# A change to a kernel

A Trainium2 kernel in raw Bass. Each change is traced through the code before it is run; then its result is given, and at the end why.

## The inputs

From the reference program:

~~~python
D_MODEL = 1024
BATCH = 1
SEQ = 256
DEPTH = 2
N_A_LAYERS = (DEPTH + 1) // 2
N_B_LAYERS = DEPTH - N_A_LAYERS
HEAD_DIM = 64
MEM_HEADS = 4
MEM_WIDTH = MEM_HEADS * HEAD_DIM
PRIMARY_WIDTH = D_MODEL - MEM_WIDTH
B_HEADS = PRIMARY_WIDTH // HEAD_DIM
CONV_CH = PRIMARY_WIDTH
CONV_WIDTH = 31
D_FF = 256 * ((8 * D_MODEL // 3 + 255) // 256)
MOBA_BLOCK = 256
MOBA_TOPK = 3
Q_CHUNK = 16
ROPE_THETA = 500000.0
ROPE_DIM = HEAD_DIM // 4
EPS = 1e-6
DEPTH_2 = 1
N_HEADS_A = 4
HEAD_DIM_A = 64
W_A = N_HEADS_A * 2 * HEAD_DIM_A
N_HEADS_B = 4
HEAD_DIM_B = D_MODEL // 8
W_B = N_HEADS_B * HEAD_DIM_B
CONV_W = 4
Q_BLOCK = 128
MLSTM_CHUNK = 64
N_IN = 4 * W_A + 5 * W_B + 2 * N_HEADS_B + 2 * D_MODEL
_drawn_inputs = setup_inputs
def setup_inputs(seed=0):
    out = dict(first_inputs(seed))
    for name, value in second_inputs(seed + 1).items():
        if name != "x":
            out[name + "_2"] = value
    return out
def setup_inputs(seed=0):
    import zlib
    import numpy as np
    out = dict(_drawn_inputs(seed))
    spreads = {}
    factors = {'ffn1_norm_g': 7.608,
     'mix_norm_g': 7.482,
     'mem_norm_g': 8.0,
     'mem_q_norm_g': 8.0,
     'mem_k_norm_g': 8.0,
     'ffn2_norm_g': 8.0,
     'a_ln_g': 48.816,
     'a_ln_b': 41.936,
     'kv_norm_g': 35.354,
     'k_norm_g': 35.449,
     'b_q_norm_g': 40.296,
     'norm_a_2': 197.76,
     'a_dw_bias': 8.0,
     'norm_pre_2': 8.0,
     'norm_post_2': 64.0,
     'b_if_2': 8.0,
     'conv_qk_2': 56.433,
     'lambda_qk_2': 8.0,
     'norm_b_2': 64.0,
     'w_a_2': 2.699,
     'w_b_2': 6.522}
    for name, (base, spread) in spreads.items():
        noise = np.random.default_rng([zlib.crc32(name.encode()), seed]).standard_normal(out[name].shape)
        drawn = base * np.exp(spread * noise) if base else spread * noise
        out[name] = __import__('jax').numpy.asarray(drawn.astype(out[name].dtype))
    for name, factor in factors.items():
        out[name] = (out[name] * factor).astype(out[name].dtype)
    return out
~~~

## The kernel

This version passes the check below. Parts that the changes do not touch are left out, as marked.

~~~python
from contextlib import ExitStack
import concourse.bass as bass
import numpy as np
from concourse import mybir
F32 = mybir.dt.float32
F32R = mybir.dt.float32r
BF16 = mybir.dt.bfloat16
I32 = mybir.dt.int32
ALU = mybir.AluOpType
ACT = mybir.ActivationFunctionType
AX = mybir.AxisListType.X
D = 1024
S = 256
FF = 2816
NEG = -1.0e30
EPS = 1e-6
NDG = 16
CONV_PE = (1, 3, 5)
CONV_DVE = (0, 2, 4)
SLOT = 1024
RAW, SPLIT, AHEAD = 7, 5, 4
def wide(ap, axis, n):
    v = ap.unsqueeze(axis)
    shape = list(v.shape)
    shape[axis] = n
    return v.broadcast_to(shape)
def rows128(row):
    return row.partition_broadcast(128)
class Program:
    def __init__(self, nc, ctx):
        self.nc, self.ctx = nc, ctx
        self.engines = {"pe": nc.tensor, "act": nc.scalar, "dve": nc.vector, "pool": nc.gpsimd, "sp": nc.sync}
        self.sems, self.counts = {}, {}
        self.seen = {e: {} for e in self.engines}
    def sem(self, name):
        if name not in self.sems:
            self.sems[name] = self.ctx.enter_context(self.nc.semaphore(name))
            self.counts[name] = 0
        return self.sems[name]
    def op(self, eng, fn, *waits, sem=None, by=1):
        self.wait(eng, *waits)
        name = f"{eng}_{sem}" if sem else f"{eng}_done"
        s = self.sem(name)
        self.counts[name] += by
        fn().then_inc(s, by)
        return (name, self.counts[name])
    def quiet(self, eng, fn, *waits):
        self.wait(eng, *waits)
        fn()
    def wait(self, eng, *waits):
        for w in waits:
            if w is None:
                continue
            name, n = w
            if self.seen[eng].get(name, 0) >= n:
                continue
            self.seen[eng][name] = n
            s = self.sems[name]
            self.engines[eng].wait_ge(s, n)
def program(nc, A, out, dbg=None):
    with ExitStack() as ctx:
        build(nc, ctx, A, out, dbg or {})
def build(nc, ctx, A, out, dbg):
    P = Program(nc, ctx)
    pe, act, dve, pool = nc.tensor, nc.scalar, nc.vector, nc.gpsimd
    def sb(name, shape, dt=F32, c=ctx):
        return c.enter_context(nc.sbuf_tensor(name, shape, dt))
    psum = ctx.enter_context(nc.psum_tensor("psum", [128, 8, 512], F32))
    bank = [psum[:, i, :] for i in range(8)]
    free = [[] for _ in range(8)]
    def V(fn, *w, sem=None):
        return P.op("dve", fn, *w, sem=sem)
    def C(fn, *w, sem=None):
        return P.op("act", fn, *w, sem=sem)
    def G(fn, *w, sem=None):
        return P.op("pool", fn, *w, sem=sem)
    def T(fn, *w, sem=None):
        return P.op("pe", fn, *w, sem=sem)
    def MM(o, l, r, start, stop, *w):
        P.quiet("pe", lambda: pe.matmul(o, l, r, start=start, stop=stop, skip_group_check=True), *w)
    def MMi(o, l, r, start, stop, *w):
        return T(lambda: pe.matmul(o, l, r, start=start, stop=stop, skip_group_check=True), *w)
    def take(b):
        P.wait("pe", *free[b])
        free[b] = []
# ... lines 86 to 94 left out
    xh = [sb(f"xh{i}", [128, 8, S], F32R) for i in range(2)]
    xl = [sb(f"xl{i}", [128, 8, S], F32R) for i in range(2)]
# ... lines 97 to 105 left out
    small = sb("small", [128, 320])
# ... lines 107 to 109 left out
    plan = []
    def slots_A(w, K, c0, n=256):
        for k in range(0, K, 4):
            plan.append((w, k, min(4, K - k), c0, n))
    def slots_B(w, K, c0, n):
        kk = SLOT // n
        for k in range(0, K, kk):
            plan.append((w, k, kk, c0, n))
    state = {"dma": 0, "split": 0, "used": 0}
    lo_done, hi_done, pe_done = [], [], []
    hooks = {}
    def at_slot(ahead, f):
        hooks.setdefault(state["used"] + ahead, []).append(f)
    def view(t, j, nk, n):
        return t[:, j, 0:nk * n].rearrange("p (k n) -> p k n", k=nk)
    loaded = []
    def load_weights(i):
        while state["dma"] <= min(i, len(plan) - 1):
            j = state["dma"]
            w, k0, nk, c0, n = plan[j]
            if j >= RAW:
                P.wait("sp", lo_done[j - RAW])
            src = w[k0 * 128:(k0 + nk) * 128, c0:c0 + n].rearrange("(k p) n -> p k n", p=128)
            dst = view(raw, j % RAW, nk, n)
            loaded.append(P.op("sp", lambda: nc.sync.dma_start(dst, src), sem=f"w{j % RAW}", by=16))
            state["dma"] += 1
    def split_to(i):
        while state["split"] <= min(i, len(plan) - 1):
# ... lines 138 to 144 left out
            th = C(lambda: act.copy(h, r), loaded[j], before, sem="hi")
            tl = V(lambda: dve.tensor_tensor(lo, r, h.bitcast(F32), ALU.subtract), th, before, sem="lo")
            hi_done.append(th)
            lo_done.append(tl)
            state["split"] += 1
            load_weights(j + RAW)
    class Slot:
        pass
    def next_slot(key):
        i = state["used"]
        for f in hooks.pop(i, []):
            f()
        assert plan[i][1:] == key, (plan[i], key)
        split_to(i + AHEAD)
        s = Slot()
        s.hi = view(whi, i % SPLIT, key[1], key[3])
        s.lo = view(wlo, i % SPLIT, key[1], key[3])
        s.th, s.tl = hi_done[i], lo_done[i]
        state["used"] += 1
        return s
    def lin_A(x, w, K, c0, b):
        take(b)
        for k0 in range(0, K, 4):
            m = min(4, K - k0)
            s = next_slot((k0, m, c0, 256))
            for k in range(m):
                kc = k0 + k
                for j in range(2):
                    o = bank[b][:, j * 256:(j + 1) * 256]
                    hi = s.hi[:, k, j * 128:(j + 1) * 128]
                    lo = s.lo[:, k, j * 128:(j + 1) * 128]
                    last = kc == K - 1 and j == 1
                    MM(o, hi, x[0][:, kc, :], kc == 0 and j == 0, False, s.th, x[2][kc][0])
                    MM(o, hi, x[1][:, kc, :], False, False, x[2][kc][1])
                    P.wait("pe", s.tl)
                    if k == m - 1 and j == 1:
                        t = T(lambda: pe.matmul(o, lo, x[0][:, kc, :], start=False, stop=last,
                                                skip_group_check=True), sem="w")
                    else:
                        MM(o, lo, x[0][:, kc, :], False, last)
            pe_done.append(t)
        return t
    def lin_B(x, w, K, c0, n, banks):
        kk = SLOT // n if n >= 64 else K
        for tt in range(2):
            for b in banks[tt]:
                take(b)
        for k0 in range(0, K, kk):
            s = next_slot((k0, kk, c0, n))
            P.wait("pe", s.th)
            for k in range(kk):
                kc = k0 + k
                P.wait("pe", x[2][kc][0], x[2][kc][1])
                for tt in range(2):
                    jobs = []
                    for xi, wi in ((0, 0), (1, 0), (0, 1)):
                        for j, b in enumerate(banks[tt]):
                            jobs.append((xi, wi, j, b))
                    for i, (xi, wi, j, b) in enumerate(jobs):
                        w0, w1 = j * 512, min(n, (j + 1) * 512)
                        o = bank[b][:, 0:w1 - w0]
                        l = x[xi][:, kc, tt * 128:(tt + 1) * 128]
                        r = (s.lo if wi else s.hi)[:, k, w0:w1]
                        st = kc == 0 and xi == 0 and wi == 0
                        sp_ = kc == K - 1 and wi == 1
                        if wi:
                            P.wait("pe", s.tl)
                        if k == kk - 1 and tt == 1 and i == len(jobs) - 1:
                            t = T(lambda o=o, l=l, r=r, sp_=sp_: pe.matmul(
                                o, l, r, start=False, stop=sp_, skip_group_check=True), sem="w")
                        else:
                            MM(o, l, r, st, sp_)
            pe_done.append(t)
            yield t
    def run(g):
        t = None
        for t in g:
            pass
        return t
    def load(dst, src, *w, slow=False, eng="sp"):
        n = state.setdefault("loads", 0)
        state["loads"] += 1
        q = nc.sync if eng == "sp" else nc.scalar
        return P.op(eng, lambda: q.dma_start(dst, src, allow_slow_non_contiguous=slow), *w, sem=f"l{n}", by=16)
    t = G(lambda: pool.memset(ident[:], 0.0))
    t_ident = G(lambda: pool.affine_select(out=ident[:], in_=ident[:], compare_op=ALU.not_equal, fill=1.0,
# ... lines 231 to 242 left out
    for tt in range(2):
# ... lines 244 to 253 left out
    row_free = [None, None]
    def rstd_of(ss, rs, n, t, width=1):
        t = G(lambda: pool.tensor_scalar(rs, ss, 1.0 / n, EPS, ALU.mult, ALU.add), t)
        return G(lambda: pool.tensor_tensor(rs, rs, mhalf[:, 0:width], ALU.pow), t)
# ... lines 258 to 277 left out
    def norm(b, ahead=(2, 3)):
        N = Norm()
        i = st_["n"] = st_.get("n", 0) + 1
        c0 = 4 * (i % 4)
# ... lines 282 to 301 left out
        def two():
            for tt in range(2):
                t = MMi(bank[b][:, 128 + tt * 128:256 + tt * 128], ones[:], diag[:, tt, :], True, True, N.td[tt])
            st_["dgfree"] = t
            N.t_row = C(lambda: act.copy(N.row, bank[b][:, 128:384]), t, row_free[N.i])
            free[b] = [N.t_row]
        at_slot(ahead[0], one)
        at_slot(ahead[1], two)
        return N
    def to_T(src_of, n_chunks, dst, d0, ready, banks, tt, skip=0):
        res = []
        for i, c in enumerate(range(0, n_chunks, 4)):
            m = min(4, n_chunks - c)
            b = banks[i % len(banks)]
            take(b)
            P.wait("pe", t_ident, *ready)
            for j in range(m):
                f = lambda b=b, j=j, c=c: pe.transpose(bank[b][:, j * 128:(j + 1) * 128], src_of(c + j), ident[:])
                if j == m - 1:
                    t = T(f)
                else:
                    P.quiet("pe", f)
            src = bank[b][:, 0:m * 128].rearrange("p (k n) -> p k n", k=m)
            oh = dst[0][:, d0 + c:d0 + c + m, tt * 128:(tt + 1) * 128]
            ol = dst[1][:, d0 + c:d0 + c + m, tt * 128:(tt + 1) * 128]
            th = C(lambda oh=oh, src=src: act.copy(oh, src), t)
            tl = V(lambda oh=oh, ol=ol, src=src: dve.tensor_tensor(ol, src, oh.bitcast(F32), ALU.subtract), th)
            free[b] = [th, tl]
            for k in range(m):
                dst[2][d0 + c + k] = [th, tl]
            res += [th, tl]
        last_T[0] = t
        return res
    last_T = [None]
    def from_rows(src, ready, g, tg, dst, banks, rs, xg, xfree):
        r = [None, None]
        for tt in range(2):
            c, t = rs[tt]
            r[tt] = V(lambda: dve.scalar_tensor_tensor(out=xg[:, tt, :], in0=src[:, tt, :], scalar=c, in1=g,
                                                       op0=ALU.mult, op1=ALU.mult), t, tg, ready, xfree)
        P.wait("act", xfree)
        for tt in range(2):
            to_T(lambda c: xg[:, tt, c * 128:(c + 1) * 128], 8, dst, 0, [r[tt]], banks[tt], tt)
        return last_T[0]
    def row_stats(src, ready, junk, jfree, c0):
        r = []
        for tt in range(2):
            s = small[:, c0 + 2 * tt:c0 + 2 * tt + 1]
            o = small[:, c0 + 2 * tt + 1:c0 + 2 * tt + 2]
            t = C(lambda: act.activation(junk[:, tt, :], src[:, tt, :], ACT.Square, accum_out=s), ready, jfree)
            r.append((o, rstd_of(s, o, D, t)))
        return r
# ... lines 354 to 396 left out
    def sqb_tmp(p):
        return htmp[:, p % 2, :]
    def head_rms(src, nh, c0, g, tg, dst, ready, sq):
        ss = small[:, c0:c0 + nh]
        rs = small[:, c0 + 16:c0 + 16 + nh]
        v = src.rearrange("p (h d) -> p h d", d=64)
        o = dst.rearrange("p (h d) -> p h d", d=64)
        q = sq.rearrange("p (h d) -> p h d", d=64)
        t = V(lambda: dve.tensor_tensor(q, v, v, ALU.mult), *ready)
        t = V(lambda: dve.reduce_sum(ss, q, AX), t)
        t = rstd_of(ss, rs, 64, t, nh)
        t = V(lambda: dve.tensor_tensor(o, v, wide(rs, 2, 64), ALU.mult), t)
        return V(lambda: dve.tensor_tensor(o, o, wide(g, 1, nh), ALU.mult), t, tg)
    def padded_T(src_of, n, dst, c0, tt, ready, b):
        take(b)
        P.wait("pe", t_ident, *ready)
        for j in range(n):
            t = T(lambda: pe.transpose(bank[b][:, j * 128:(j + 1) * 128], src_of(j), ident[:]))
        for e in range(2):
            q = slice(64 * e, 64 * e + 64)
            src = bank[b][q, 0:n * 128].rearrange("p (k n) -> p k n", k=n)
            o = dst[q, 2 * c0 + e:2 * (c0 + n):2, tt * 128:(tt + 1) * 128]
            t = C(lambda: act.copy(o, src), t)
        free[b] = [t]
        return t
    def plain_T(src_of, n, dst_of, ready, b, eng="act"):
        take(b)
        P.wait("pe", t_ident, *ready)
        for j in range(n):
            f = lambda j=j: pe.transpose(bank[b][:, j * 128:(j + 1) * 128], src_of(j), ident[:])
# ... lines 427 to 435 left out
        free[b] = [t]
        return t
    def attend(jobs, pbuf, ptbuf, att, sbase, banks, vbank):
        n = len(jobs)
        st = [dict() for _ in jobs]
        pf, ptf = [None] * 3, [None] * 2
        done = []
        def scores(i):
# ... lines 444 to 447 left out
            take(b + 1)
            P.wait("pe", *ready)
            ps = psum[:, b:b + 2, 0:kw]
            for h, (qT, kT, vv) in enumerate(heads):
# ... lines 452 to 514 left out
        for i in range(n + 2):
# ... lines 516 to 521 left out
            yield done[-1] if done else None
    def dump(name, ap, *w):
        if name in dbg:
            t = load(dbg[name], ap, *w)
            dumps.append(t)
            for e in ("dve", "act", "pe", "pool"):
                P.wait(e, t)
    dumps = []
    DA = {k: A[k] for k in A}
    def plan_ffn(which, l):
        for p in range(FF // 256):
            slots_A(DA[which + "_w_gate"][l], 8, p * 256)
            slots_A(DA[which + "_w_up"][l], 8, p * 256)
        for p in range(4):
            slots_A(DA[which + "_w_down"][l], 22, p * 256)
    ain = DA["a_w_in"][0]
    win = DA["w_in_2"][0]
# ... lines 539 to 548 left out
    plan_ffn("ffn1", 1)
    slots_B(DA["w_kv"], 8, 0, 768)
    slots_B(DA["b_w_in"][0], 8, 0, D)
    slots_B(DA["w_kv"], 8, 768, 768)
    for p in range(4):
        slots_A(DA["w_o"][1], 8, p * 256)
    plan_ffn("ffn2", 1)
    for c in range(4):
        slots_A(win, 8, 2048 + c * 256)
    plan.append((win, 0, 8, 4608, 8))
    for c in range(4):
        slots_A(win, 8, c * 256)
    slots_B(win, 8, 3072, 512)
    slots_B(win, 8, 1024, 512)
    for c0 in (1536, 3584, 4096):
        slots_B(win, 8, c0, 512)
    for c in range(8):
        slots_A(win, 8, 4616 + c * 256)
    for c in range(4):
        slots_A(DA["w_a_2"][0], 4, c * 256)
        slots_A(DA["w_b_2"][0], 4, c * 256)
    slots_B(DA["w_out_2"][0], 8, 0, D)
    LOWB = [[0, 1], [2, 3]]
    htmp = sb("htmp", [128, 2, 512])
    X0, X1 = (xh[0], xl[0], [[None, None]] * 8), (xh[1], xl[1], [[None, None]] * 8)
    X0, X1 = [(xh[i], xl[i], [[None, None] for _ in range(8)]) for i in range(2)]
    mm = ExitStack()
    mem = sb("memt", [128, 2, D], F32, mm)
    gn = sb("gnm", [128, D], F32, mm)
    st0 = ExitStack()
    xn = sb("xn", [128, 2, D], F32, st0)
    xg0 = mkv2[:].rearrange("p l t n -> p l (t n)")
    grow = sb("grow", [8, D], F32, st0)
    t_x = [load(xn[:, tt, :], A["x"][0, tt * 128:(tt + 1) * 128, :]) for tt in range(2)]
    gains = [A["ffn1_norm_g"][0:1], A["mix_norm_g"][0:1], A["ffn2_norm_g"][0:1],
             A["kv_norm_g"].rearrange("(a d) -> a d", a=1), A["ffn1_norm_g"][1:2], A["mix_norm_g"][1:2],
             A["ffn2_norm_g"][1:2], A["norm_pre_2"][0:1]]
    t_gr = [load(grow[i:i + 1, :], g, eng="act") for i, g in enumerate(gains)]
    load_weights(2)
    thg = []
    for i, nm in enumerate(("mem_q_norm_g", "mem_k_norm_g")):
# ... lines 590 to 597 left out
    free[4] = [t_gcol]
    for p in range(4):
        for tt in range(2):
# ... lines 601 to 606 left out
        free[p] = [t]
# ... lines 608 to 611 left out
    N = norm(5)
# ... lines 613 to 615 left out
    for e in ("act", "dve"):
        P.wait(e, h_done[3], ("pe_done", P.counts["pe_done"]))
    def run_ffn(which, l, x, N, targets):
        c = ExitStack()
        gh = sb(f"gh{which}{l}", [128, 22, S], F32R, c)
        gl = sb(f"gl{which}{l}", [128, 22, S], F32R, c)
        gr = sb(f"gr{which}{l}", [128, 2, 512], F32, c)
        pr = sb(f"pr{which}{l}", [128, 2, 512], F32, c)
        r = ffn(DA[which + "_w_gate"][l], DA[which + "_w_up"][l], DA[which + "_w_down"][l], x, N,
                (gh, gl, gr, pr), targets)
        c.close()
        return r
    rsm = []
    def mem_stats():
        rsm.extend(row_stats(mem, t_mem, xg0, None, 24))
    def mem_first():
        t = from_rows(mem, t_mem, gn[:], t_gn0, X1, [[4, 5], [6, 7]], rsm, xg0, None)
        rsm.append(load(gn[:], rows128(A["mem_norm_g"][1]), t))
    at_slot(12, mem_stats)
    at_slot(16, mem_first)
    x0_last = run_ffn("ffn1", 0, X0, N, [(1, X0, None)])
    N = norm(4)
# ... lines 638 to 662 left out
    def load_taps():
        take(7)
        P.wait("pe", t_ident, *tr_)
        for c in range(6):
            t = T(lambda: pe.transpose(bank[7][:, c * 34:(c + 1) * 34], rows[:, c * 128:(c + 1) * 128],
                                       ident[0:34, 0:34]))
        st_["taps"] = V(lambda: dve.tensor_copy(taps[:].rearrange("p a b -> p (a b)"), bank[7][:, 0:204]), t)
        free[7] = [st_["taps"]]
# ... lines 671 to 673 left out
    def diags(upto):
        while len(dgt) < min(upto, 31 * len(CONV_PE)):
            i = len(dgt)
            c, k = CONV_PE[i // 31], i % 31
            w = dgfree[i - NDG] if i >= NDG else None
            if i % 3 == 2:
                dgt.append(G(lambda: pool.tensor_scalar(dgs[:, i % NDG, :], ident[:], taps[:, c, k:k + 1], None,
                                                        ALU.mult), st_["taps"], w))
            else:
                dgt.append(C(lambda: act.activation(dgs[:, i % NDG, :], ident[:], ACT.Copy, scale=taps[:, c, k:k + 1]),
                             st_["taps"], w))
# ... lines 685 to 702 left out
    def conv_pe(cs, b):
        for c in cs:
# ... lines 705 to 715 left out
            yield
    def some(gen, n):
        for _ in range(n):
            next(gen, None)
# ... lines 720 to 723 left out
        ba, bg = (0, 1) if p % 2 == 0 else (2, 3)
        t1 = lin_A(X0, ain, 8, p * 256, ba)
        t2 = lin_A(X0, ain, 8, 768 + p * 256, bg)
# ... lines 727 to 732 left out
        free[bg] = [tr]
        ts = C(lambda: act.activation(s_, r, ACT.Sigmoid), tr, sgf[p % 2])
        ta = V(lambda: dve.tensor_tensor(r, b3(ba), wide(N.row, 1, 2), ALU.mult), ts, t1)
        free[ba] = [ta]
# ... lines 737 to 745 left out
    x0_last = tq
    tqs = []
    for tt in range(2):
# ... lines 749 to 753 left out
    def mem_kv(l, x, bk, each):
        for t in lin_B(x, DA["w_mem_kv"][l], 8, 0, 512, bk):
            each()
        for tt in range(2):
            b = bk[tt][0]
            t2 = C(lambda: act.copy(mkv[l][:, tt, :], bank[b][:]), t)
            free[b] = [t2]
            tmv[l].append(t2)
            t3 = head_rms(mkv[l][:, tt, 0:256], 4, 32 + 64 * tt, hg[:, 2 + l, :], thg[2 + l],
                          mkv[l][:, tt, 0:256], [t2], sq[:, tt, :])
            tmk[l].append(plain_T(lambda j: mkv[l][:, tt, j * 128:(j + 1) * 128], 2,
                                  kTm[l][:, :, tt * 128:(tt + 1) * 128], [t3], bk[tt][0]))
    mem_kv(0, X1, [[4], [5]], lambda: some(cd, 4))
    x1_last = pe_done[-1]
    some(cp, 8)
    some(cd, 10)
    P.wait("dve", x0_last)
    from_rows(mem, t_mem, gn[:], rsm[2], X0, LOWB, rsm, xg, None)
    some(cp, 8)
    def mem_jobs(l, qTp, ready, oc0):
        jobs = []
        for tt in range(2):
            for c in range(2):
                heads = []
                for h in range(2):
                    heads.append((lambda tt, c=c, h=h: qTp[:, 2 * c + h, tt * 128:(tt + 1) * 128],
                                  lambda kw, c=c: kTm[l][:, c, :],
                                  lambda k, c=c, h=h: mkv[l][:, k, 256 + (2 * c + h) * 64:256 + (2 * c + h + 1) * 64]))
                jobs.append((tt, False, heads, oc0 + c * 128, ready + tmk[l] + tmv[l]))
        return jobs
    tqT = []
    for tt in range(2):
# ... lines 786 to 794 left out
    XS = X1
    P.wait("act", x1_last)
    P.wait("dve", x1_last)
    for tt in range(2):
        to_T(lambda c: att[:, tt, c * 128:(c + 1) * 128], 2, XS, 6, [tatt], [tt], tt)
# ... lines 800 to 805 left out
    free[2] = [tm]
# ... lines 807 to 811 left out
        t2 = MMi(bank[3][:, 0:S], ln1[:], hcv[:, c, :], c == 0, c == 5, ts)
    next(gm)
    t2 = V(lambda: dve.tensor_scalar(stat[:, 1, :], bank[3][:, 0:S], EPS, None, ALU.add), t2)
    free[3] = [t2]
# ... lines 816 to 830 left out
    x0_last = pe_done[-1]
# ... lines 832 to 847 left out
    x1_last = pe_done[-1]
    N = norm(4)
# ... lines 850 to 852 left out
    for e in ("dve", "act"):
        P.wait(e, x1_last, ("act_done", P.counts["act_done"]) if e == "dve" else ("dve_done", P.counts["dve_done"]),
               *dumps)
    x0_last = run_ffn("ffn2", 0, X0, N, [(3, X1, x1_last), (4, X0, None)])
    N = norm(4)
# ... lines 858 to 872 left out
    x0_last = run_ffn("ffn1", 1, X0, N, [(5, X0, None)])
    N = norm(7)
# ... lines 875 to 879 left out
    for tt in range(2):
# ... lines 881 to 892 left out
    k0 = rd[:, :, 0, :]
# ... lines 894 to 899 left out
    def rope(x, tt, nh, tmp, t):
        v = x.rearrange("p (h d) -> p h d", d=64)
        x1, x2 = v[:, :, 0:8], v[:, :, 8:16]
        co = wide(cs[:, tt, 0, :], 1, nh)
        si = wide(cs[:, tt, 1, :], 1, nh)
        m = [tmp[:, i, :].rearrange("p (h d) -> p h d", d=8) for i in range(4)]
        for o, a, b in ((m[0], x1, co), (m[1], x2, si), (m[2], x2, co), (m[3], x1, si)):
            u = V(lambda: dve.tensor_tensor(o, a, b, ALU.mult), t, t_cs)
        V(lambda: dve.tensor_tensor(x1, m[0], m[1], ALU.subtract), u)
        return V(lambda: dve.tensor_tensor(x2, m[2], m[3], ALU.add), u)
# ... lines 910 to 921 left out
    tzq = G(lambda: pool.memset(qT[:], 0.0))
    def out_rows(dst, b, n, c, t, tc, eng):
        if eng == "act":
            u = C(lambda: act.activation(dst, bank[b][:, 0:n], ACT.Copy, scale=c), t, tc)
        else:
            u = V(lambda: dve.tensor_scalar(dst, bank[b][:, 0:n], c, None, ALU.mult), t, tc)
        free[b] = [u]
        return u
    BQ = [[0, 1], [2, 3]]
    BV = [[4, 5], [6, 0]]
    KB = [[4, 5], [6, 0]]
# ... lines 933 to 935 left out
    BQ = [[1, 2], [3, 4]]
# ... lines 937 to 939 left out
    for tt in range(2):
# ... lines 941 to 946 left out
    x0_last = t
    rp = [(out_rows(qn[:, tt, 0:512], BQ[tt][0], 512, N.col[tt], t, N.t_col, "act"),
           out_rows(qn[:, tt, 512:1024], BQ[tt][1], 512, N.col[tt], t, N.t_col, "dve")) for tt in range(2)]
    BV = [[5, 6], [7, 0]]
# ... lines 951 to 953 left out
    for tt in range(2):
# ... lines 955 to 959 left out
    for tt in range(2):
# ... lines 961 to 963 left out
        v2 = head_rms(qn[:, tt, 768:], 4, 44 + 64 * tt, hg[:, 1, :], thg[1], qn[:, tt, 768:], [w], sq[:, tt, 768:])
# ... lines 965 to 968 left out
    for tt in range(2):
# ... lines 970 to 977 left out
    for tt in range(2):
# ... lines 979 to 984 left out
    for tt in range(2):
# ... lines 986 to 990 left out
        jobs += [j for j in mem_jobs(1, qT[:, 12:16, :], [tqT[tt]], 768) if j[0] == tt]
    P.wait("act", x1_last)
    P.wait("dve", x1_last)
    ga_ = attend(jobs, pbuf, ptbuf, att, 160, [0, 2, 4, 6], 5)
    for n_, tatt in enumerate(ga_):
# ... lines 996 to 1002 left out
    x1_last = pe_done[-1]
    N = norm(6)
# ... lines 1005 to 1009 left out
    x0_last = run_ffn("ffn2", 1, X0, N, [(7, X0, None)])
    N = norm(4)
# ... lines 1012 to 1014 left out
    vb = sb("vb", [128, 2, 512], F32, mx)
    zob = sb("zob", [128, 3, 2, 512], F32, mx)
    qk = sb("qk", [128, 8, 3 + S], F32, mx)
    qkc = sb("qkc", [128, 8, S], F32, mx)
    aq = sb("aq", [128, 8, S], F32, mx)
    ak = sb("ak", [128, 4, S], F32, mx)
# ... lines 1021 to 1025 left out
    oa = sb("oa", [128, 2, 512], F32, mx)
    ob = sb("ob", [128, 2, 512], F32, mx)
# ... lines 1028 to 1031 left out
    ga_t = qk[:].rearrange("p a b -> p (a b)")[:, 0:2048].rearrange("p (a b) -> p a b", b=S)
    gb_t = aq
    nab = va
# ... lines 1035 to 1043 left out
    def load_ctap():
        take(5)
        P.wait("pe", t_crow)
        for c in range(8):
            t = T(lambda: pe.transpose(bank[5][:, c * 4:(c + 1) * 4], crow[:, c * 128:(c + 1) * 128], ident[0:4, 0:4]))
        st_["ctap"] = V(lambda: dve.tensor_copy(ctap[:].rearrange("p a b -> p (a b)"), bank[5][:, 0:32]), t)
        free[5] = [st_["ctap"]]
        st_["pf0"] = t
    at_slot(3, load_ctap)
    tcv4 = [None] * 8
    def conv4():
        for c2 in range(0, 8, 2):
            t = {}
            for k in range(4):
                for c in (c2, c2 + 1):
# ... lines 1059 to 1066 left out
                    yield
    def scaled(o, b, t, q=slice(0, 128)):
        return V(lambda: dve.tensor_tensor(o, bank[b][q, :].rearrange("p (a n) -> p a n", a=2),
                                           wide(N.row[q], 1, 2), ALU.mult), t, N.t_row)
# ... lines 1071 to 1086 left out
    lam_init = 0.8 - 0.6
# ... lines 1088 to 1090 left out
    s = next_slot((0, 8, 4608, 8))
    P.wait("pe", s.th, s.tl)
    for tt in range(2):
        b = 5 + tt
# ... lines 1095 to 1102 left out
        free[b] = [u]
# ... lines 1104 to 1116 left out
        free[b] = [u]
# ... lines 1118 to 1143 left out
    free[4] = [t]
# ... lines 1145 to 1148 left out
    for tt in range(2):
        u = V(lambda: dve.tensor_scalar(vb[:, tt, :], bank[5 + tt][:], N.col[tt], None, ALU.mult), t, N.t_col)
        free[5 + tt] = [u]
    t_vb = u
    t = run(lin_B(X0, win, 8, 1024, 512, [[4], [7]]))
    for tt, b in enumerate((4, 7)):
        u = V(lambda: dve.tensor_scalar(va[:, tt, :], bank[b][:], N.col[tt], None, ALU.mult), t, N.t_col)
        free[b] = [u]
    t_va = u
    tzo = []
    tgab = []
    def rest():
        for i, c0 in enumerate((1536, 3584, 4096)):
            for t in lin_B(X0, win, 8, c0, 512, [[6], [7]]):
                yield
            for tt in range(2):
                u = V(lambda: dve.tensor_scalar(zob[:, i, tt, :], bank[6 + tt][:], N.col[tt], None, ALU.mult), t)
                free[6 + tt] = [u]
            tzo.append(u)
        for c in range(8):
            b = 6 + c % 2
            t = lin_A(X0, win, 8, 4616 + c * 256, b)
            g_ = ga_t if c < 4 else gb_t
            u = scaled(g_[:, 2 * (c % 4):2 * (c % 4) + 2, :], b, t)
            free[b] = [u]
            tgab.append(u)
            yield
    rg = rest()
    st = [dict() for _ in range(8)]
    pf, ptf = [st_["pf0"]] * 3, [None] * 2
    toa = []
    def d_scores(i):
        tt, h = i // 4, i % 4
        kw = 128 * (tt + 1)
        b = 2 * (i % 2)
        take(b)
        take(b + 1)
        P.wait("pe", t_alib, t_identb, *taT)
        ps = psum[:, b:b + 2, 0:kw]
        for c in range(2):
            MM(ps[:, c, :], aq[:, 2 * h + c, tt * 128:(tt + 1) * 128], ak[:, h, 0:kw], True, False)
            t = MMi(ps[:, c, :], identb[:], alib[:, tt, h, 0:kw], False, True)
        col0 = 160 + 12 * (i % 3)
        mx_, nb, sm, rc = (small[:, col0 + 2 * q:col0 + 2 * q + 2] for q in range(4))
        t = V(lambda: dve.reduce_max(mx_, ps, AX), t, st[i - 3]["fin"] if i >= 3 else None)
        t = V(lambda: dve.tensor_scalar(nb, mx_, -0.125, None, ALU.mult), t)
        p = pbuf[:, i % 3, 0:2 * kw].rearrange("p (c k) -> p c k", c=2)
# ... lines 1196 to 1198 left out
        free[b] = free[b + 1] = [te]
# ... lines 1200 to 1205 left out
    def pv_turn(st, i):
        s = st[i]
        nk = s["kw"] // 128
        take(4)
        P.wait("pe", s["tp"])
        for k in range(nk):
            t = T(lambda: pe.transpose(bank[4][:, k * 128:(k + 1) * 128], s["p"][:, k * 128:(k + 1) * 128], ident[:]))
        pf[i % 3] = t
        s["pt"] = C(lambda: act.copy(ptbuf[:, i % 2, 0:nk * 128], bank[4][:, 0:nk * 128]), t, ptf[i % 2])
        free[4] = [s["pt"]]
    def pv_values(st, i, v, tv, b):
        h = i % 4
        s = st[i]
        nk = s["kw"] // 128
        take(b)
        P.wait("pe", s["pt"], tv)
        for k in range(nk):
            t = T(lambda: pe.matmul(bank[b][:, 0:128], ptbuf[:, i % 2, k * 128:(k + 1) * 128],
                                    v[:, k, h * 128:(h + 1) * 128], start=k == 0, stop=k == nk - 1,
                                    skip_group_check=True))
        ptf[i % 2] = t
        return t
# ... lines 1228 to 1241 left out
    for _ in diff():
        next(rg, None)
    dump("oa", oa[:], toa[-1])
    t_na = load(nab[:, 0, :], rows128(A["norm_a_2"][0]), toa[-1], eng="act")
    t_nb = load(nab[:, 1, :], rows128(A["norm_b_2"][0]), toa[-1], eng="act")
    st2 = [dict() for _ in range(8)]
    tob = []
    wdf = [None, None]
    def m_scores(i):
        tt, h = i // 4, i % 4
# ... lines 1252 to 1274 left out
        free[b] = [te, t]
# ... lines 1276 to 1281 left out
        st2[i].update(r=r, tr=t)
    def mlstm():
        for i in range(10):
            if i < 8:
                m_scores(i)
            if 0 <= i - 1 < 8:
                pv_turn(st2, i - 1)
            if 0 <= i - 2 < 8:
                j = i - 2
                t = pv_values(st2, j, vb, t_vb, 5)
                u = V(lambda: dve.tensor_scalar(ob[:, j // 4, (j % 4) * 128:(j % 4 + 1) * 128],
                                                bank[5][:, 0:128], st2[j]["r"], None, ALU.mult), t, st2[j]["tr"])
                free[5] = [u]
                st2[j]["fin"] = u
                tob.append(u)
            yield
    for _ in mlstm():
        next(rg, None)
    dump("ob", ob[:], tob[-1])
    for _ in rg:
        pass
    f1 = lambda i: zob[:, i].rearrange("p a b -> p (a b)")
    tsg = C(lambda: act.activation(f1(1), f1(1), ACT.Sigmoid), tzo[1])
    tsa = C(lambda: act.activation(f1(0), f1(0), ACT.Silu), tzo[0])
    tsb = C(lambda: act.activation(f1(2), f1(2), ACT.Silu), tzo[2])
    tgs = []
    for c in range(4):
        v = (ga_t if c < 2 else gb_t)[:, 4 * (c % 2):4 * (c % 2) + 4, :]
        tgs.append(C(lambda: act.activation(v, v, ACT.Sigmoid), tgab[2 * c + 1], tgab[2 * c]))
    sqs = qkc[:].rearrange("p a b -> p (a b)")
    def head128(x, z, ng, tng, mul, ready, tz_, c0):
        v = x.rearrange("p (g d) -> p g d", d=128)
        q = sqs[:, 0:1024].rearrange("p (g d) -> p g d", d=128)
        ss, r_ = small[:, c0:c0 + 8], small[:, c0 + 8:c0 + 16]
        t = V(lambda: dve.tensor_tensor(q, v, v, ALU.mult), *ready)
        t = V(lambda: dve.reduce_sum(ss, q, AX), t)
        t = rstd_of(ss, r_, 128, t, 8)
        if mul != 1.0:
            t = V(lambda: dve.tensor_scalar(r_, r_, mul, None, ALU.mult), t)
        t = V(lambda: dve.tensor_tensor(v, v, wide(r_, 2, 128), ALU.mult), t)
        v2 = x.rearrange("p (t n) -> p t n", t=2)
        t = V(lambda: dve.tensor_tensor(v2, v2, wide(ng, 1, 2), ALU.mult), t, tng)
        return V(lambda: dve.tensor_tensor(x, x, z, ALU.mult), t, tz_)
    flat = lambda a: a.rearrange("p a b -> p (a b)")
    toaf = head128(flat(oa[:]), f1(0), nab[:, 0, :], t_na, 1.0 - lam_init, toa, tsa, 200)
    t = V(lambda: dve.tensor_tensor(flat(ob[:]), flat(ob[:]), f1(1), ALU.mult), tsg, *tob)
    tobf = head128(flat(ob[:]), f1(2), nab[:, 1, :], t_nb, 1.0, [t], tsb, 216)
    dump("ya", oa[:], toaf)
    dump("yb", ob[:], tobf)
    P.wait("act", x1_last)
    P.wait("dve", x1_last)
    for tt in range(2):
        to_T(lambda c: oa[:, tt, c * 128:(c + 1) * 128], 4, X1, 0, [toaf], [2 * tt], tt)
    for tt in range(2):
        to_T(lambda c: ob[:, tt, c * 128:(c + 1) * 128], 4, X1, 4, [tobf], [2 * tt + 1], tt)
    YA = (xh[1], xl[1], X1[2])
    YB = (xh[1][:, 4:8, :], xl[1][:, 4:8, :], X1[2][4:8])
    x0_last = ("pe_w", P.counts["pe_w"])
    P.wait("act", x0_last)
    P.wait("dve", x0_last)
    gn = zob[:, 0].rearrange("p a b -> p (a b)")
    t_gn = load(gn, rows128(A["norm_post_2"][0]), toaf, eng="act")
    xrow = zob[:, 1:3].rearrange("p i a b -> p i (a b)")
    tsq = []
    for c in range(4):
        ba, bb = (4, 5) if c % 2 == 0 else (6, 7)
        t1 = lin_A(YA, DA["w_a_2"][0], 4, c * 256, ba)
        t2 = lin_A(YB, DA["w_b_2"][0], 4, c * 256, bb)
        oa_ = ga_t[:, 2 * c:2 * c + 2, :].rearrange("p a b -> p (a b)")
        ob_ = gb_t[:, 2 * c:2 * c + 2, :].rearrange("p a b -> p (a b)")
        u1 = V(lambda: dve.tensor_tensor(oa_, oa_, bank[ba][:], ALU.mult), t1, *tgs)
        free[ba] = [u1]
        u2 = V(lambda: dve.tensor_tensor(ob_, ob_, bank[bb][:], ALU.mult), t2)
        free[bb] = [u2]
        u = V(lambda: dve.tensor_tensor(oa_, oa_, ob_, ALU.add), u1, u2)
        oh = X0[0][:, 2 * c:2 * c + 2, :].rearrange("p a b -> p (a b)")
        ol = X0[1][:, 2 * c:2 * c + 2, :].rearrange("p a b -> p (a b)")
        th = C(lambda: act.copy(oh, oa_), u)
        tl = V(lambda: dve.tensor_tensor(ol, oa_, oh.bitcast(F32), ALU.subtract), th)
        X0[2][2 * c] = X0[2][2 * c + 1] = [th, tl]
    thr = []
    for tt in range(2):
        for j in range(2):
            b = 4 + 2 * tt + j
            take(b)
            P.wait("pe", *h_done)
            for c in range(4):
                t = T(lambda: pe.transpose(bank[b][:, c * 128:(c + 1) * 128],
                                           hT[:, 4 * j + c, tt * 128:(tt + 1) * 128], ident[:]))
            t = V(lambda: dve.tensor_copy(xrow[:, tt, j * 512:(j + 1) * 512], bank[b][:]), t, tobf)
            free[b] = [t]
            thr.append(t)
    t = run(lin_B(X0, DA["w_out_2"][0], 8, 0, D, LOWB))
    sqf = aq[:].rearrange("p a b -> p (a b)").rearrange("p (a b) -> p a b", b=D)
    fin = qkc[:].rearrange("p a b -> p (a b)").rearrange("p (a b) -> p a b", b=D)
    outs = []
    for tt in range(2):
        ps = psum[:, 2 * tt:2 * tt + 2, :].rearrange("p a b -> p (a b)")
        ss, rr = small[:, 240 + 2 * tt:241 + 2 * tt], small[:, 241 + 2 * tt:242 + 2 * tt]
        u = C(lambda: act.activation(sqf[:, tt, :], ps, ACT.Square, accum_out=ss), t)
        r_ = rstd_of(ss, rr, D, u)
        for j in range(2):
            q = slice(j * 512, (j + 1) * 512)
            v = V(lambda: dve.scalar_tensor_tensor(out=fin[:, tt, q], in0=ps[:, q], scalar=rr, in1=gn[:, q],
                                                   op0=ALU.mult, op1=ALU.mult), r_, t_gn)
            v = V(lambda: dve.tensor_tensor(fin[:, tt, q], fin[:, tt, q], xrow[:, tt, q], ALU.add), v)
            outs.append(load(out[0, tt * 128:(tt + 1) * 128, q], fin[:, tt, q], v))
    mx.close()
    P.wait("sp", *outs, *dumps)
    assert state["used"] == len(plan) and not hooks
_INS = ['x', 'mem', 'positions', 'ffn1_norm_g', 'ffn1_w_gate', 'ffn1_w_up', 'ffn1_w_down', 'mix_norm_g',
        'mem_norm_g', 'w_mem_kv', 'mem_q_norm_g', 'mem_k_norm_g', 'w_o', 'ffn2_norm_g', 'ffn2_w_gate',
        'ffn2_w_up', 'ffn2_w_down', 'a_w_in', 'a_dw_kernel', 'a_dw_bias', 'a_ln_g', 'a_ln_b', 'kv_norm_g',
        'w_kv', 'k_norm_g', 'b_w_in', 'b_q_norm_g', 'norm_pre_2', 'norm_post_2', 'w_in_2', 'b_if_2',
        'conv_qk_2', 'lambda_qk_2', 'norm_a_2', 'norm_b_2', 'w_a_2', 'w_b_2', 'w_out_2']
def kernel(**inputs):
    import numpy as _np
    import concourse.bacc as _bacc
    from concourse import mybir as _mybir
    from concourse.bass_utils import run_bass_kernel_spmd as _run
    nc = _bacc.Bacc("TRN2", target_bir_lowering=False, num_devices=1)
    arrays, args = {}, {}
    for name in _INS:
        a = _np.ascontiguousarray(inputs[name])
        arrays[f"in_{name}"] = a
        args[name] = nc.dram_tensor(f"in_{name}", a.shape, _mybir.dt.from_np(a.dtype), kind="ExternalInput").ap()
    out = nc.dram_tensor("out_0", (1, S, D), _mybir.dt.float32, kind="ExternalOutput").ap()
# ... lines 1409 to 1412 left out
~~~

## The check

Each version is built for the chip and then run in the instruction-level simulator with its race detector on. The run must end, and the outputs must be finite and agree with the reference within bounds. A version can fail by a data race, a semaphore race, a deadlock, NaN or inf, wrong values, a read of memory that it has not written, or a refusal by the build. The simulator fills memory that was never written with NaN and refuses most reads of bytes that still belong to an earlier tile. The race detector takes semaphore waits and drains, with what follows from them, as order. Queue order serves between TensorE's matmuls and transposes, except in the row-tile case below; on another engine it does not order a compute instruction's write after an earlier compute instruction's read, whatever the distance. It also counts as data races, when nothing orders them, two engines on one PSUM bank and 32-partition quadrant, reads included; two matmuls from different row tiles of one tiling mode into one bank and quadrant; and two Pool instructions in which different Q7 cores both read or both write the same 16 partitions, the cores being counted from each operand's start partition. A wait on an engine's compute instruction covers its earlier compute instructions. Most reads of SBUF or PSUM bytes last written under another tensor's name are refused, padding included.

## Change 1, to the kernel above

~~~diff
--- before.py
+++ after.py
@@ -163,6 +163,8 @@
         state["used"] += 1
         return s
     def lin_A(x, w, K, c0, b):
+        return run(lin_A_steps(x, w, K, c0, b))
+    def lin_A_steps(x, w, K, c0, b):
         take(b)
         for k0 in range(0, K, 4):
             m = min(4, K - k0)
@@ -183,13 +185,14 @@
                     else:
                         MM(o, lo, x[0][:, kc, :], False, last)
             pe_done.append(t)
-        return t
-    def lin_B(x, w, K, c0, n, banks):
+            yield t
+    tail_done = [[None, None], [None, None]]
+    def lin_B(x, w, K, c0, n, banks, tail=0):
         kk = SLOT // n if n >= 64 else K
         for tt in range(2):
             for b in banks[tt]:
                 take(b)
-        for k0 in range(0, K, kk):
+        for k0 in range(0, K - tail, kk):
             s = next_slot((k0, kk, c0, n))
             P.wait("pe", s.th)
             for k in range(kk):
@@ -216,6 +219,16 @@
                             MM(o, l, r, st, sp_)
             pe_done.append(t)
             yield t
+        ss = [next_slot((k, 1, c0, n)) for k in range(K - tail, K)]
+        for tt in range(2 if tail else 0):
+            for j, b in enumerate(banks[tt]):
+                w0, w1 = j * 512, (j + 1) * 512
+                for k, s in zip(range(K - tail, K), ss):
+                    l = [x[i][:, k, tt * 128:(tt + 1) * 128] for i in range(2)]
+                    MM(bank[b][:], l[0], s.hi[:, 0, w0:w1], False, False, s.th, x[2][k][0])
+                    MM(bank[b][:], l[1], s.hi[:, 0, w0:w1], False, False, x[2][k][1])
+                    t = MMi(bank[b][:], l[0], s.lo[:, 0, w0:w1], False, k == K - 1, s.tl)
+                tail_done[tt][j] = t
     def run(g):
         t = None
         for t in g:
@@ -564,9 +577,9 @@
         slots_B(win, 8, c0, 512)
     for c in range(8):
         slots_A(win, 8, 4616 + c * 256)
-    for c in range(4):
-        slots_A(DA["w_a_2"][0], 4, c * 256)
-        slots_A(DA["w_b_2"][0], 4, c * 256)
+    for nm in ("w_a_2", "w_b_2"):
+        for c in range(4):
+            slots_A(DA[nm][0], 4, c * 256)
     slots_B(DA["w_out_2"][0], 8, 0, D)
     LOWB = [[0, 1], [2, 3]]
     htmp = sb("htmp", [128, 2, 512])
@@ -1167,12 +1180,12 @@
             tzo.append(u)
         for c in range(8):
             b = 6 + c % 2
-            t = lin_A(X0, win, 8, 4616 + c * 256, b)
+            for t in lin_A_steps(X0, win, 8, 4616 + c * 256, b):
+                yield
             g_ = ga_t if c < 4 else gb_t
             u = scaled(g_[:, 2 * (c % 4):2 * (c % 4) + 2, :], b, t)
             free[b] = [u]
             tgab.append(u)
-            yield
     rg = rest()
     st = [dict() for _ in range(8)]
     pf, ptf = [st_["pf0"]] * 3, [None] * 2
@@ -1295,71 +1308,56 @@
                 st2[j]["fin"] = u
                 tob.append(u)
             yield
-    for _ in mlstm():
+    f1 = lambda i: zob[:, i].rearrange("p a b -> p (a b)")
+    flat = lambda a: a.rearrange("p a b -> p (a b)")
+    tsg = C(lambda: act.activation(f1(1), f1(1), ACT.Sigmoid), tzo[1])
+    tsa = C(lambda: act.activation(f1(0), f1(0), ACT.Silu), tzo[0])
+    def head128(x, z, ng, tng, mul, ready, tz_, c0, scratch, res):
+        v = x.rearrange("p (g d) -> p g d", d=128)
+        q = scratch.rearrange("p (g d) -> p g d", d=128)
+        ss, r_ = small[:, c0:c0 + 8], small[:, c0 + 8:c0 + 16]
+        t = V(lambda: dve.tensor_tensor(q, v, v, ALU.mult), *ready)
+        yield
+        t = V(lambda: dve.reduce_sum(ss, q, AX), t)
+        t = rstd_of(ss, r_, 128, t, 8)
+        yield
+        if mul != 1.0:
+            t = V(lambda: dve.tensor_scalar(r_, r_, mul, None, ALU.mult), t)
+        t = V(lambda: dve.tensor_tensor(v, v, wide(r_, 2, 128), ALU.mult), t)
+        yield
+        v2 = x.rearrange("p (t n) -> p t n", t=2)
+        t = V(lambda: dve.tensor_tensor(v2, v2, wide(ng, 1, 2), ALU.mult), t, tng)
+        yield
+        res.append(V(lambda: dve.tensor_tensor(x, x, z, ALU.mult), t, tz_))
+    toaf, tobf = [], []
+    def ya_steps():
+        yield from head128(flat(oa[:]), f1(0), nab[:, 0, :], t_na, 1.0 - lam_init, toa, tsa, 200,
+                           flat(aq)[:, 0:1024], toaf)
+        dump("ya", oa[:], toaf[0])
+        P.wait("act", x1_last)
+        P.wait("dve", x1_last)
+        for tt in range(2):
+            yield
+            to_T(lambda c: oa[:, tt, c * 128:(c + 1) * 128], 4, X1, 0, [toaf[0]], [3], tt)
+    ya = ya_steps()
+    for i, _ in enumerate(mlstm()):
         next(rg, None)
+        if i > 0:
+            next(ya, None)
+            next(rg, None)
+    some(ya, 9)
     dump("ob", ob[:], tob[-1])
     for _ in rg:
         pass
-    f1 = lambda i: zob[:, i].rearrange("p a b -> p (a b)")
-    tsg = C(lambda: act.activation(f1(1), f1(1), ACT.Sigmoid), tzo[1])
-    tsa = C(lambda: act.activation(f1(0), f1(0), ACT.Silu), tzo[0])
     tsb = C(lambda: act.activation(f1(2), f1(2), ACT.Silu), tzo[2])
+    t = V(lambda: dve.tensor_tensor(flat(ob[:]), flat(ob[:]), f1(1), ALU.mult), tsg, *tob)
+    run(head128(flat(ob[:]), f1(2), nab[:, 1, :], t_nb, 1.0, [t], tsb, 216, flat(qkc[:])[:, 0:1024], tobf))
+    dump("yb", ob[:], tobf[0])
     tgs = []
     for c in range(4):
         v = (ga_t if c < 2 else gb_t)[:, 4 * (c % 2):4 * (c % 2) + 4, :]
         tgs.append(C(lambda: act.activation(v, v, ACT.Sigmoid), tgab[2 * c + 1], tgab[2 * c]))
-    sqs = qkc[:].rearrange("p a b -> p (a b)")
-    def head128(x, z, ng, tng, mul, ready, tz_, c0):
-        v = x.rearrange("p (g d) -> p g d", d=128)
-        q = sqs[:, 0:1024].rearrange("p (g d) -> p g d", d=128)
-        ss, r_ = small[:, c0:c0 + 8], small[:, c0 + 8:c0 + 16]
-        t = V(lambda: dve.tensor_tensor(q, v, v, ALU.mult), *ready)
-        t = V(lambda: dve.reduce_sum(ss, q, AX), t)
-        t = rstd_of(ss, r_, 128, t, 8)
-        if mul != 1.0:
-            t = V(lambda: dve.tensor_scalar(r_, r_, mul, None, ALU.mult), t)
-        t = V(lambda: dve.tensor_tensor(v, v, wide(r_, 2, 128), ALU.mult), t)
-        v2 = x.rearrange("p (t n) -> p t n", t=2)
-        t = V(lambda: dve.tensor_tensor(v2, v2, wide(ng, 1, 2), ALU.mult), t, tng)
-        return V(lambda: dve.tensor_tensor(x, x, z, ALU.mult), t, tz_)
-    flat = lambda a: a.rearrange("p a b -> p (a b)")
-    toaf = head128(flat(oa[:]), f1(0), nab[:, 0, :], t_na, 1.0 - lam_init, toa, tsa, 200)
-    t = V(lambda: dve.tensor_tensor(flat(ob[:]), flat(ob[:]), f1(1), ALU.mult), tsg, *tob)
-    tobf = head128(flat(ob[:]), f1(2), nab[:, 1, :], t_nb, 1.0, [t], tsb, 216)
-    dump("ya", oa[:], toaf)
-    dump("yb", ob[:], tobf)
-    P.wait("act", x1_last)
-    P.wait("dve", x1_last)
-    for tt in range(2):
-        to_T(lambda c: oa[:, tt, c * 128:(c + 1) * 128], 4, X1, 0, [toaf], [2 * tt], tt)
-    for tt in range(2):
-        to_T(lambda c: ob[:, tt, c * 128:(c + 1) * 128], 4, X1, 4, [tobf], [2 * tt + 1], tt)
-    YA = (xh[1], xl[1], X1[2])
-    YB = (xh[1][:, 4:8, :], xl[1][:, 4:8, :], X1[2][4:8])
-    x0_last = ("pe_w", P.counts["pe_w"])
-    P.wait("act", x0_last)
-    P.wait("dve", x0_last)
-    gn = zob[:, 0].rearrange("p a b -> p (a b)")
-    t_gn = load(gn, rows128(A["norm_post_2"][0]), toaf, eng="act")
-    xrow = zob[:, 1:3].rearrange("p i a b -> p i (a b)")
-    tsq = []
-    for c in range(4):
-        ba, bb = (4, 5) if c % 2 == 0 else (6, 7)
-        t1 = lin_A(YA, DA["w_a_2"][0], 4, c * 256, ba)
-        t2 = lin_A(YB, DA["w_b_2"][0], 4, c * 256, bb)
-        oa_ = ga_t[:, 2 * c:2 * c + 2, :].rearrange("p a b -> p (a b)")
-        ob_ = gb_t[:, 2 * c:2 * c + 2, :].rearrange("p a b -> p (a b)")
-        u1 = V(lambda: dve.tensor_tensor(oa_, oa_, bank[ba][:], ALU.mult), t1, *tgs)
-        free[ba] = [u1]
-        u2 = V(lambda: dve.tensor_tensor(ob_, ob_, bank[bb][:], ALU.mult), t2)
-        free[bb] = [u2]
-        u = V(lambda: dve.tensor_tensor(oa_, oa_, ob_, ALU.add), u1, u2)
-        oh = X0[0][:, 2 * c:2 * c + 2, :].rearrange("p a b -> p (a b)")
-        ol = X0[1][:, 2 * c:2 * c + 2, :].rearrange("p a b -> p (a b)")
-        th = C(lambda: act.copy(oh, oa_), u)
-        tl = V(lambda: dve.tensor_tensor(ol, oa_, oh.bitcast(F32), ALU.subtract), th)
-        X0[2][2 * c] = X0[2][2 * c + 1] = [th, tl]
-    thr = []
+    xrow = [flat(ak[:]), flat(vb[:])]
     for tt in range(2):
         for j in range(2):
             b = 4 + 2 * tt + j
@@ -1368,24 +1366,56 @@
             for c in range(4):
                 t = T(lambda: pe.transpose(bank[b][:, c * 128:(c + 1) * 128],
                                            hT[:, 4 * j + c, tt * 128:(tt + 1) * 128], ident[:]))
-            t = V(lambda: dve.tensor_copy(xrow[:, tt, j * 512:(j + 1) * 512], bank[b][:]), t, tobf)
+            t = C(lambda: act.copy(xrow[tt][:, j * 512:(j + 1) * 512], bank[b][:]), t)
             free[b] = [t]
-            thr.append(t)
-    t = run(lin_B(X0, DA["w_out_2"][0], 8, 0, D, LOWB))
-    sqf = aq[:].rearrange("p a b -> p (a b)").rearrange("p (a b) -> p a b", b=D)
-    fin = qkc[:].rearrange("p a b -> p (a b)").rearrange("p (a b) -> p a b", b=D)
+    t_xrow = t
+    YA = (xh[1], xl[1], X1[2])
+    YB = (xh[1][:, 4:8, :], xl[1][:, 4:8, :], X1[2][4:8])
+    x0_last = ("pe_w", P.counts["pe_w"])
+    P.wait("act", x0_last)
+    P.wait("dve", x0_last)
+    gn = f1(0)
+    t_gn = load(gn, rows128(A["norm_post_2"][0]), toaf[0], eng="act")
+    ta_ = [lin_A(YA, DA["w_a_2"][0], 4, c * 256, c) for c in range(4)]
+    for tt in range(2):
+        to_T(lambda c: ob[:, tt, c * 128:(c + 1) * 128], 4, X1, 4, [tobf[0]], [4 + tt], tt)
+    ua = []
+    for c in range(4):
+        ga_c = flat(ga_t[:, 2 * c:2 * c + 2, :])
+        ua.append(V(lambda: dve.tensor_tensor(ga_c, ga_c, bank[c][:], ALU.mult), ta_[c], *tgs))
+        free[c] = [ua[c]]
+    for c in range(4):
+        bb = 4 + (c + 2) % 4
+        t2 = lin_A(YB, DA["w_b_2"][0], 4, c * 256, bb)
+        oa_ = ga_t[:, 2 * c:2 * c + 2, :].rearrange("p a b -> p (a b)")
+        ob_ = gb_t[:, 2 * c:2 * c + 2, :].rearrange("p a b -> p (a b)")
+        u2 = V(lambda: dve.tensor_tensor(ob_, ob_, bank[bb][:], ALU.mult), t2)
+        free[bb] = [u2]
+        u = V(lambda: dve.tensor_tensor(oa_, oa_, ob_, ALU.add), ua[c], u2)
+        oh = X0[0][:, 2 * c:2 * c + 2, :].rearrange("p a b -> p (a b)")
+        ol = X0[1][:, 2 * c:2 * c + 2, :].rearrange("p a b -> p (a b)")
+        th = C(lambda: act.copy(oh, oa_), u)
+        tl = V(lambda: dve.tensor_tensor(ol, oa_, oh.bitcast(F32), ALU.subtract), th)
+        X0[2][2 * c] = X0[2][2 * c + 1] = [th, tl]
+    t = run(lin_B(X0, DA["w_out_2"][0], 8, 0, D, LOWB, tail=4))
     outs = []
     for tt in range(2):
-        ps = psum[:, 2 * tt:2 * tt + 2, :].rearrange("p a b -> p (a b)")
-        ss, rr = small[:, 240 + 2 * tt:241 + 2 * tt], small[:, 241 + 2 * tt:242 + 2 * tt]
-        u = C(lambda: act.activation(sqf[:, tt, :], ps, ACT.Square, accum_out=ss), t)
-        r_ = rstd_of(ss, rr, D, u)
+        sq_, fin = flat(aq)[:, tt * 1024:(tt + 1) * 1024], flat(qkc[:])[:, tt * 1024:(tt + 1) * 1024]
+        ss, rr = small[:, 240 + 4 * tt:242 + 4 * tt], small[:, 242 + 4 * tt:243 + 4 * tt]
+        q = [slice(j * 512, (j + 1) * 512) for j in range(2)]
+        u, v = [], []
         for j in range(2):
-            q = slice(j * 512, (j + 1) * 512)
-            v = V(lambda: dve.scalar_tensor_tensor(out=fin[:, tt, q], in0=ps[:, q], scalar=rr, in1=gn[:, q],
-                                                   op0=ALU.mult, op1=ALU.mult), r_, t_gn)
-            v = V(lambda: dve.tensor_tensor(fin[:, tt, q], fin[:, tt, q], xrow[:, tt, q], ALU.add), v)
-            outs.append(load(out[0, tt * 128:(tt + 1) * 128, q], fin[:, tt, q], v))
+            b = 2 * tt + j
+            u.append(C(lambda: act.activation(sq_[:, q[j]], bank[b][:], ACT.Square, accum_out=ss[:, j:j + 1]),
+                       tail_done[tt][j]))
+            v.append(V(lambda: dve.tensor_tensor(fin[:, q[j]], bank[b][:], gn[:, q[j]], ALU.mult), u[j], t_gn))
+        r_ = G(lambda: pool.tensor_tensor(rr, ss[:, 0:1], ss[:, 1:2], ALU.add), *u)
+        r_ = rstd_of(rr, rr, D, r_)
+        for j in range(2):
+            w = V(lambda: dve.scalar_tensor_tensor(out=fin[:, q[j]], in0=fin[:, q[j]], scalar=rr,
+                                                   in1=xrow[tt][:, q[j]], op0=ALU.mult, op1=ALU.add),
+                  r_, v[j], t_xrow)
+            outs.append(load(out[0, tt * 128:(tt + 1) * 128, q[j]], fin[:, q[j]], w, eng="sp" if j else "act"))
     mx.close()
     P.wait("sp", *outs, *dumps)
     assert state["used"] == len(plan) and not hooks
~~~

### Trace

1. The diff, in order.
 - `lin_A` now runs a generator, `lin_A_steps`, which yields after each slot.
 - `lin_B` gains `tail`: the last `tail` chunks run bank by bank and fill `tail_done`.
 - The plan lists four `w_a_2` slots, then four `w_b_2` slots.
 - `rest` yields inside `lin_A_steps`, on banks 6 and 7.
 - `head128` becomes a generator with a scratch argument. `ya_steps` normalises and transposes `oa` during `mlstm`, using `aq[0:1024]` and bank 3. `tsg` and `tsa` move ahead of `mlstm`.
 - `xrow` becomes `ak` and `vb`, written by ScalarE from banks 4 to 7.
 - `YA` and `YB` are built, four `w_a_2` products go to banks 0 to 3, the `ob` transposes use banks 4 and 5, and the `w_b_2` products use banks 6, 7, 4, 5.
 - The ending squares and scales per bank, adds two partial sums on Pool, and stores on two queues.

2. Do the split generators keep slot order? Only `rg` takes slots during `mlstm`; `ya` takes none. `pe_done.append(t)` still precedes each yield. Bank 6 or 7 stays open across yields, but `free[b]` is set only after `scaled`, and the next product goes to the other bank. `run` is defined below `lin_A` but before any call. Closed.

3. Count of `rest`: `lin_B` with n=512 has kk=2, so 4 yields, three times 12; `lin_A_steps` with K=8 gives 2 yields, eight times 16; total 28. The definition of `diff` is left out. The old total was 12+8=20, which fits 10 turns of `diff` and 10 of `mlstm`. On that count the new calls are 10+10+9=29. `tzo[0]` is appended at call 5 and `tzo[1]` at call 9, both before `tsg` and `tsa` need them.

4. Does the scratch `flat(aq)[:, 0:1024]` collide with `gb_t = aq`? The first `ya` turn is at i=1, between calls 12 and 13. The multiply waits on all of `toa`, hence on the PE reads of `aq` in `diff`. The reduce comes at i=2. `scaled` for c=0 is issued at call 15, and for c=4 at call 23. By then VectorE has waited on `rstd_of`, whose Pool input waited on the reduce. The overwrite is ordered.

5. `ya` turns: 1 multiply, 2 reduce and power, 3 scale, 4 gain, 5 last multiply plus the waits on `x1_last`, 6 transpose tt=0, 7 transpose tt=1. These fall at i=1 to 7, inside the nine available. Bank 3 is guarded by `take(3)` and `free[3] = [th, tl]`. The banks and `small` columns of `m_scores` are in left-out lines, so no claim rests on them. For the printed part, `head128` uses columns 200 to 215 and `d_scores` reaches at most 191.

6. Who last read `ak` and `vb` before `xrow` overwrites them? TensorE did, in `d_scores` and `pv_values`. The ScalarE copy waits on `t`, a later transpose on TensorE, which covers its earlier instructions. Both sizes are 1024 floats: 4×256 and 2×512. Banks 4 to 7 are taken through `free`. Fine.

7. Now the transposed `ob`. The new order is:
 `YA = (xh[1], xl[1], X1[2])`
 `YB = (xh[1][:, 4:8, :], xl[1][:, 4:8, :], X1[2][4:8])`
 then `ta_ = [lin_A(YA, ...)]`, then `to_T(..., 4, X1, 4, [tobf[0]], [4 + tt], tt)`.
 `YA` holds the list itself, and chunks 0 to 3 were filled by `ya_steps`. `YB` holds a slice, which Python copies at that line. Is the copy refreshed? `to_T` ends with `dst[2][d0 + c + k] = [th, tl]`, which puts a new list in `X1[2][4..7]` and does not change the old inner lists. `YB[2]` therefore keeps the tokens of the former use of X1. In the earlier code `YB` was built after both `to_T` calls.

8. Does another wait order TensorE after those copies? The first `lin_A(YB, ..., c=0)` has bb = 4+(0+2)%4 = 6. `take(6)` waits on the ScalarE `xrow` copy for tt=1, j=0, issued before the `ob` copies. Its operand waits are `x[2][kc][0]` and `x[2][kc][1]`, the stale ones, already seen or older.

9. Could `s.th` or `s.tl` cover it? Let this slot be i. The `w_a_2` slots are i-4 to i-1. `next_slot` calls `split_to(used + AHEAD)` with `AHEAD = 4`, so slot i was split when i-4 was used, at `lin_A(YA, c=0)`, before the `to_T` calls. Its `act_hi` and `dve_lo` increments precede the `ob` copies, so waiting for them does not cover later instructions. Slot i+4 is split at this moment, but TensorE does not wait on it here.

10. Does the transpose itself help? For tt=1, `take(5)` waits on an `xrow` copy; `free[4] = [th, tl]` from tt=0 is only consumed when bank 4 is next taken. That is c=2 (bb=4), and bank 5 at c=3. So c=0 (bank 6) and c=1 (bank 7) read `xh[1][:, 4:8, :]` and `xl[1][:, 4:8, :]` with nothing ordering them after `act.copy(oh, src)` and the VectorE subtraction. The Trainium skill's overview says the engines run in parallel and synchronise only through semaphores. This is a read-after-write pair across engines on SBUF, present on every schedule.

11. The tail of `lin_B`: n=1024, kk=1, K-tail=4. The first tail call splits up to the last slot; index L-1 would need `pe_done[L-6]` if the left-out `before` keeps the SPLIT distance, and L-4 entries exist. Four slots occupy four distinct places of five. Start is set at kc=0 only, and stop at k=7. `ss` is empty when tail=0.

12. The ending: ScalarE reads bank 2tt+j after `tail_done[tt][j]`, and VectorE reads it after `u[j]`, while TensorE is on another bank. `sq_` in `aq` follows the reads of `gb_t` through `th`, `tl` and the tail. Pool's operands are SBUF `small` columns 240 to 247 and `mhalf`. `fin` in `qkc` follows `tobf`. `gn` is loaded after `toaf[0]`, the last reader of `f1(0)`. No fault here.

13. Weighing: the scratch reuse, the moved activations and the tail close on printed lines. The stale slice `X1[2][4:8]` does not: the first two `w_b_2` products lack any wait on the writers of their moving operand. The written bytes hold old finite X1 data, so without a detector wrong values would be the risk; with it, the unordered accesses are expected to be reported first. The forecast is a data race on `xh[1]`/`xl[1]` chunks 4 to 7.

Verdict before the run: it fails with a data race (chance of passing: 3 in 100).

### Result

The version failed with a data race.

~~~text
RaceCondition: Single-core race (core 0)
WRITE(xh1) without proper synchronization with prior op READ(xh1) which is PE instruction #9218, but this WRITE is only synchronized with PE instructions through #9208.
Prior Instruction I-16380 :  PE Matmult out=[dt.float32@psum_set+3328:[[4096, 128], [1, 256]]] in=[dt.float32r@xh1_set+1024:[[2048, 128], [1, 256]], dt.float32r@wlo_set+1152:[[5120, 128], [1, 128]]] start_tensor_calc=False stop_tensor_calc=False tile_size=(128, 128) tile_position=(0, 0) 
Current Instruction I-16348 : ACT TensorCopy wait:S[pe_done]>=435 out=[dt.float32r@xh1_set+1024:[[2048, 128], [256, 4], [1, 128]]] in=[dt.float32@psum_set+2048:[[4096, 128], [1, 512]]]  update:S[act_done]++1
~~~

## Trying a fix

Steps 7 to 10 found it. The write is the `ob` copy for tt=0 from bank 4 (psum+2048) into chunk 4 (xh1+1024); the read, #9218, is the bank 6 product (psum+3328, j=1) of `lin_A(YB, ...)`, ten PE instructions past #9208. `YB` must be sliced after both `to_T` calls.

~~~diff
--- before.py
+++ after.py
@@ -1371,5 +1371,4 @@
     t_xrow = t
     YA = (xh[1], xl[1], X1[2])
-    YB = (xh[1][:, 4:8, :], xl[1][:, 4:8, :], X1[2][4:8])
     x0_last = ("pe_w", P.counts["pe_w"])
     P.wait("act", x0_last)
@@ -1380,4 +1379,5 @@
     for tt in range(2):
         to_T(lambda c: ob[:, tt, c * 128:(c + 1) * 128], 4, X1, 4, [tobf[0]], [4 + tt], tt)
+    YB = (xh[1][:, 4:8, :], xl[1][:, 4:8, :], X1[2][4:8])
     ua = []
     for c in range(4):
~~~

The slice now holds the tt=1 tokens, whose counts on `act_done` and `dve_done` also cover tt=0, so every `w_b_2` product waits for both copies. The awaited copies depend only on transposes queued earlier on TensorE, so no cycle appears, and no space is added. The remaining risk is a fault in the tail or the ending that this race hid; the printed banks, `small` columns and buffers there look ordered. Chance of passing: 90 in 100.

The patched version passed the check.

The patched version passed: the moved slice cures the race as checked; it was not run on a chip. It gives up no part of the change, only reads that were too early. "must be sliced after both `to_T` calls" is too strong, since fresh tokens put into `YB[2]` would also serve. "depend only on transposes" is false: each VectorE subtraction also waits on its ScalarE copy `th`. "into chunk 4" is too narrow: the copy starts at chunk 4 and writes the tt=0 half of chunks 4 to 7.

## Why change 1 failed

A wait protects an operand only if its token is that of the operand's latest writer, or of work ordered after that writer; a Python slice copies the tokens that stand in the list at that line. The code decides this, with the rule in the Trainium skill's overview that engines synchronise only through semaphores. Before the change `YB` was sliced after the `ob` transposes. The missing read-after-write order is reported as an unordered write because the read ran first. On a chip TensorE could multiply X1's older contents (not run).

The trace in hindsight. The forecast was right. Step 7 decided it, with steps 8 to 10 excluding other waits.

Step 11 is false in "The first tail call splits up to the last slot": `split_to(i + AHEAD)` reaches L-1 at the main loop's last slot, L-5. If the left-out `before` keeps the SPLIT distance, the entry needed there, L-6, already exists.

Step 12 is false in "columns 240 to 247": the slices use 240 to 242 and 244 to 246.

Step 10 omits that c=2 takes only bank 4's tokens, so its reads of the tt=1 half were unordered too; step 13's "first two" has the same gap.

Step 13 is also false in "close on printed lines": the scratch reuse and the moved activations rest on the left-out `diff`, and the tail on the left-out `before`.

Step 3 partly rests on the left-out `diff`, step 5 leaves `m_scores` open, and step 11 rests on the left-out `before`. The patched version passed with these parts unchanged, which settles those doubts for the check.

To carry over. When a change reorders producer and consumer set-up, check whether a sliced list of semaphore tokens is taken before the calls that replace its entries. Then check whether bank and weight-slot waits happen to cover the operand.
